# Feed-forward pipeline rework: right operands one step ahead, plain products for part of the last pair, weight staging moved into the phase pools

A Trainium2 kernel in Tile, reviewed for correctness before it was run.

## The reference

~~~python
import math
import jax, jax.numpy as jnp
from jax import lax
import numpy as np
D_MODEL = 2048
BATCH = 1
SEQ = 256
DEPTH = 2
N_MIXERS = 2
N_DIFF_LAYERS = (DEPTH + 1) // 2
N_MLA_LAYERS = DEPTH // 2
DIFF_HEAD_DIM = 128
DIFF_V_DIM = 2 * DIFF_HEAD_DIM
DIFF_HEADS = D_MODEL // DIFF_V_DIM
DIFF_QK_WIDTH = 2 * DIFF_HEADS * DIFF_HEAD_DIM
DIFF_QKV_WIDTH = 2 * DIFF_QK_WIDTH + DIFF_HEADS * DIFF_V_DIM
MLA_HEADS = D_MODEL // 128
MLA_Q_LORA = 512
MLA_KV_LORA = 512
MLA_NOPE_DIM = 128
MLA_ROPE_DIM = 64
MLA_V_DIM = 128
MLA_DOWN_WIDTH = MLA_Q_LORA + MLA_KV_LORA + MLA_ROPE_DIM
ROPE_THETA = 10000.0
def _round_up(n, m):
    return ((n + m - 1) // m) * m
FFN_HIDDEN = _round_up(-(-8 * D_MODEL // 3), 256)
Q_BLOCK = 128
EPS = 1e-6
kernel_name = "hybrid_diffattn_mla_swiglu_sandwich"
def _rmsnorm(x, g):
    xf = x.astype(jnp.float32)
    y = xf * lax.rsqrt(jnp.mean(xf * xf, axis=-1, keepdims=True) + EPS)
    return (y * g.astype(jnp.float32)).astype(x.dtype)
def _seq_blocks(t):
    b, h, s, d = t.shape
    return t.reshape(b, h, s // Q_BLOCK, Q_BLOCK, d).transpose(2, 0, 1, 3, 4)
def _unblock(o):
    nb, b, h, qb, d = o.shape
    return o.transpose(1, 2, 0, 3, 4).reshape(b, h, nb * qb, d)
def _pos_blocks(positions):
    b, s = positions.shape
    return positions.reshape(b, s // Q_BLOCK, Q_BLOCK).transpose(1, 0, 2)
def _causal_mask(blk, s):
    q_idx = blk * Q_BLOCK + jnp.arange(Q_BLOCK)
    k_idx = jnp.arange(s)
    return k_idx[None, :] <= q_idx[:, None]
def _masked_softmax(scores, causal):
    return jax.nn.softmax(jnp.where(causal, scores, -jnp.inf), axis=-1)
def _alibi_slopes(n_heads):
    return jnp.exp2(-8.0 * jnp.arange(1, n_heads + 1, dtype=jnp.float32) / n_heads)
def _rope_tables(positions, dim):
    inv_freq = ROPE_THETA ** (-jnp.arange(0, dim, 2, dtype=jnp.float32) / dim)
    ang = positions.astype(jnp.float32)[..., None] * inv_freq
    return jnp.cos(ang), jnp.sin(ang)
def _apply_rope(x, cos, sin):
    x1, x2 = jnp.split(x, 2, axis=-1)
    cos = cos.astype(x.dtype)
    sin = sin.astype(x.dtype)
    return jnp.concatenate([x1 * cos - x2 * sin, x2 * cos + x1 * sin], axis=-1)
def _diff_attention(h, w_qkv, lam, subln, w_o, positions, layer_idx):
    b, s, _ = h.shape
    H, dk, dv = DIFF_HEADS, DIFF_HEAD_DIM, DIFF_V_DIM
    qkv = h @ w_qkv
    q, k, v = jnp.split(qkv, [DIFF_QK_WIDTH, 2 * DIFF_QK_WIDTH], axis=-1)
    q = q.reshape(b, s, H, 2, dk).transpose(0, 2, 3, 1, 4)
    k = k.reshape(b, s, H, 2, dk).transpose(0, 2, 3, 1, 4)
    v = v.reshape(b, s, H, dv).transpose(0, 2, 1, 3)
    q1, q2 = q[:, :, 0], q[:, :, 1]
    k1, k2 = k[:, :, 0], k[:, :, 1]
    lambda_init = 0.8 - 0.6 * math.exp(-0.3 * layer_idx)
    lf = lam.astype(jnp.float32)
    lam_full = jnp.exp(jnp.sum(lf[0] * lf[1])) - jnp.exp(jnp.sum(lf[2] * lf[3])) + lambda_init
    slopes = _alibi_slopes(H)
    scale = dk ** -0.5
    pos_k = positions.astype(jnp.float32)
    def block(args):
        blk, q1b, q2b, pq = args
        dist = jnp.abs(pq.astype(jnp.float32)[:, :, None] - pos_k[:, None, :])
        bias = -slopes[None, :, None, None] * dist[:, None]
        causal = _causal_mask(blk, s)
        s1 = jnp.einsum('bhqd,bhkd->bhqk', q1b, k1).astype(jnp.float32) * scale + bias
        s2 = jnp.einsum('bhqd,bhkd->bhqk', q2b, k2).astype(jnp.float32) * scale + bias
        p = _masked_softmax(s1, causal) - lam_full * _masked_softmax(s2, causal)
        return jnp.einsum('bhqk,bhkd->bhqd', p.astype(v.dtype), v)
    nb = s // Q_BLOCK
    o = lax.map(block, (jnp.arange(nb), _seq_blocks(q1), _seq_blocks(q2), _pos_blocks(positions)))
    o = _unblock(o)
    o = _rmsnorm(o, subln) * (1.0 - lambda_init)
    o = o.transpose(0, 2, 1, 3).reshape(b, s, H * dv)
    return o @ w_o
def _mla(h, w_down, q_norm, kv_norm, w_uq, w_ukv, w_o, positions):
    b, s, _ = h.shape
    H = MLA_HEADS
    c = h @ w_down
    cq, ckv, k_rope = jnp.split(c, [MLA_Q_LORA, MLA_Q_LORA + MLA_KV_LORA], axis=-1)
    q = (_rmsnorm(cq, q_norm) @ w_uq).reshape(b, s, H, MLA_NOPE_DIM + MLA_ROPE_DIM)
    kv = (_rmsnorm(ckv, kv_norm) @ w_ukv).reshape(b, s, H, MLA_NOPE_DIM + MLA_V_DIM)
    q_nope, q_rope = jnp.split(q, [MLA_NOPE_DIM], axis=-1)
    k_nope, v = jnp.split(kv, [MLA_NOPE_DIM], axis=-1)
    cos, sin = _rope_tables(positions, MLA_ROPE_DIM)
    q_rope = _apply_rope(q_rope, cos[:, :, None], sin[:, :, None])
    k_rope = _apply_rope(k_rope, cos, sin)
    q_nope = q_nope.transpose(0, 2, 1, 3)
    q_rope = q_rope.transpose(0, 2, 1, 3)
    k_nope = k_nope.transpose(0, 2, 1, 3)
    v = v.transpose(0, 2, 1, 3)
    scale = (MLA_NOPE_DIM + MLA_ROPE_DIM) ** -0.5
    def block(args):
        blk, qnb, qrb = args
        causal = _causal_mask(blk, s)
        sc = (jnp.einsum('bhqd,bhkd->bhqk', qnb, k_nope)
              + jnp.einsum('bhqr,bkr->bhqk', qrb, k_rope)).astype(jnp.float32) * scale
        p = _masked_softmax(sc, causal)
        return jnp.einsum('bhqk,bhkd->bhqd', p.astype(v.dtype), v)
    nb = s // Q_BLOCK
    o = lax.map(block, (jnp.arange(nb), _seq_blocks(q_nope), _seq_blocks(q_rope)))
    o = _unblock(o).transpose(0, 2, 1, 3).reshape(b, s, H * MLA_V_DIM)
    return o @ w_o
def _swiglu(h, w_in, w_out):
    g, u = jnp.split(h @ w_in, [FFN_HIDDEN], axis=-1)
    return (jax.nn.silu(g) * u) @ w_out
def setup_inputs(seed: int = 0) -> dict:
    key = jax.random.key(seed)
    ks = jax.random.split(key, 16)
    f32 = jnp.float32
    def dense(k, shape, fan_in):
        return jax.random.normal(k, shape, f32) * fan_in ** -0.5
    def gain(k, shape):
        return 1.0 + 0.02 * jax.random.normal(k, shape, f32)
    x = jax.random.normal(ks[0], (BATCH, SEQ, D_MODEL), f32)
    offset = jax.random.randint(ks[1], (BATCH, 1), 0, 4096, dtype=jnp.int32)
    positions = offset + jnp.arange(SEQ, dtype=jnp.int32)[None, :]
    norm_gains = gain(ks[2], (DEPTH, 4, D_MODEL))
    diff_w_qkv = dense(ks[3], (N_DIFF_LAYERS, D_MODEL, DIFF_QKV_WIDTH), D_MODEL)
    diff_lambda = 0.1 * jax.random.normal(ks[4], (N_DIFF_LAYERS, 4, DIFF_HEAD_DIM), f32)
    diff_subln = gain(ks[5], (N_DIFF_LAYERS, DIFF_V_DIM))
    diff_w_o = dense(ks[6], (N_DIFF_LAYERS, DIFF_HEADS * DIFF_V_DIM, D_MODEL), DIFF_HEADS * DIFF_V_DIM)
    mla_w_down = dense(ks[7], (N_MLA_LAYERS, D_MODEL, MLA_DOWN_WIDTH), D_MODEL)
    mla_q_norm = gain(ks[8], (N_MLA_LAYERS, MLA_Q_LORA))
    mla_kv_norm = gain(ks[9], (N_MLA_LAYERS, MLA_KV_LORA))
    mla_w_uq = dense(ks[10], (N_MLA_LAYERS, MLA_Q_LORA, MLA_HEADS * (MLA_NOPE_DIM + MLA_ROPE_DIM)), MLA_Q_LORA)
    mla_w_ukv = dense(ks[11], (N_MLA_LAYERS, MLA_KV_LORA, MLA_HEADS * (MLA_NOPE_DIM + MLA_V_DIM)), MLA_KV_LORA)
    mla_w_o = dense(ks[12], (N_MLA_LAYERS, MLA_HEADS * MLA_V_DIM, D_MODEL), MLA_HEADS * MLA_V_DIM)
    ffn_w_in = dense(ks[13], (DEPTH, D_MODEL, 2 * FFN_HIDDEN), D_MODEL)
    ffn_w_out = dense(ks[14], (DEPTH, FFN_HIDDEN, D_MODEL), FFN_HIDDEN)
    return {"x": x, "positions": positions, "norm_gains": norm_gains,
            "diff_w_qkv": diff_w_qkv, "diff_lambda": diff_lambda, "diff_subln": diff_subln, "diff_w_o": diff_w_o,
            "mla_w_down": mla_w_down, "mla_q_norm": mla_q_norm, "mla_kv_norm": mla_kv_norm,
            "mla_w_uq": mla_w_uq, "mla_w_ukv": mla_w_ukv, "mla_w_o": mla_w_o,
            "ffn_w_in": ffn_w_in, "ffn_w_out": ffn_w_out}
def reference(x, positions, norm_gains, diff_w_qkv, diff_lambda, diff_subln, diff_w_o,
              mla_w_down, mla_q_norm, mla_kv_norm, mla_w_uq, mla_w_ukv, mla_w_o,
              ffn_w_in, ffn_w_out):
    for i in range(DEPTH):
        g = norm_gains[i]
        hm = _rmsnorm(x, g[0])
        j = i // N_MIXERS
        if i % N_MIXERS == 0:
            y = _diff_attention(hm, diff_w_qkv[j], diff_lambda[j], diff_subln[j], diff_w_o[j], positions, i)
        else:
            y = _mla(hm, mla_w_down[j], mla_q_norm[j], mla_kv_norm[j], mla_w_uq[j], mla_w_ukv[j], mla_w_o[j], positions)
        x = x + _rmsnorm(y, g[1])
        y = _swiglu(_rmsnorm(x, g[2]), ffn_w_in[i], ffn_w_out[i])
        x = x + _rmsnorm(y, g[3])
    return x
_drawn_inputs = setup_inputs
def setup_inputs(seed=0):
    import zlib
    import numpy as np
    out = dict(_drawn_inputs(seed))
    spreads = {}
    factors = {'diff_subln': 2.667, 'mla_q_norm': 8.0, 'mla_kv_norm': 4.625}
    for name, (base, spread) in spreads.items():
        noise = np.random.default_rng([zlib.crc32(name.encode()), seed]).standard_normal(out[name].shape)
        drawn = base * np.exp(spread * noise) if base else spread * noise
        out[name] = __import__('jax').numpy.asarray(drawn.astype(out[name].dtype))
    for name, factor in factors.items():
        out[name] = (out[name] * factor).astype(out[name].dtype)
    return out
~~~

## The kernel before

This version passed the check below.

Parts that the change does not touch are left out, as marked.

~~~python
import math
from contextlib import ExitStack
import concourse.bass as bass
import concourse.tile as tile
from concourse import mybir
from concourse.masks import make_identity
from concourse._compat import with_exitstack
F32 = mybir.dt.float32
F32R = mybir.dt.float32r
BF16 = mybir.dt.bfloat16
I32 = mybir.dt.int32
AF = mybir.ActivationFunctionType
ALU = mybir.AluOpType
AX = mybir.AxisListType
P = 128
SEQ = 256
NT = SEQ // P
D = 2048
KC = D // P
CW = 512
NCG = D // CW
FFN = 5632
NBLK = FFN // CW
EPS = 1e-6
DIFF_HEADS = 8
MLA_HEADS = 16
LAMBDA_INIT = 0.8 - 0.6 * math.exp(-0.3 * 0)
MASKED = -1e30
MAGIC = 12582912.0
TWO_PI_A = 6.28125
TWO_PI_B = 0.0019350051879882812
TWO_PI_C = 2.0 * math.pi - TWO_PI_A - TWO_PI_B
PI_BELOW = 3.1415925
@with_exitstack
def trunk_kernel(ctx: ExitStack, tc: tile.TileContext, a: dict):
    nc = tc.nc
    PSUM = bass.MemoryType.PSUM
    const = ctx.enter_context(tc.tile_pool(name="const", bufs=1))
    xpool = ctx.enter_context(tc.tile_pool(name="xpool", bufs=1))
    mid = ctx.enter_context(tc.tile_pool(name="mid", bufs=5))
    ypool = ctx.enter_context(tc.tile_pool(name="ypool", bufs=1))
    wst = ctx.enter_context(tc.tile_pool(name="wst", bufs=2))
    whi = ctx.enter_context(tc.tile_pool(name="whi", bufs=6))
    wlo = ctx.enter_context(tc.tile_pool(name="wlo", bufs=6))
    gp = ctx.enter_context(tc.tile_pool(name="gp", bufs=3))
    small = ctx.enter_context(tc.tile_pool(name="small", bufs=4))
    sb = ctx.enter_context(tc.tile_pool(name="sb", bufs=2))
    tr = ctx.enter_context(tc.tile_pool(name="tr", bufs=2, space=PSUM))
    mm = sba = wr = wp = None
    def attention_pools(stack):
        nonlocal mm, sba
        sba = stack.enter_context(tc.tile_pool(name="sba", bufs=2))
        mm = stack.enter_context(tc.tile_pool(name="mm", bufs=6, space=PSUM))
    def ffn_pools(stack):
        nonlocal mm, wr, wp
        wr = stack.enter_context(tc.tile_pool(name="wr", bufs=3))
        mm = stack.enter_context(tc.tile_pool(name="mm", bufs=4, space=PSUM))
        wp = stack.enter_context(tc.tile_pool(name="wp", bufs=2, space=PSUM))
    def load_split(src, shape, loads=1, parts=1):
        w = wst.tile([P] + shape, F32, tag="w", name="w")
        n = shape[0] // loads
        for i in range(loads):
            nc.sync.dma_start(w[:, i * n : (i + 1) * n], src[:, i * n : (i + 1) * n])
        return split_weight(w, shape, parts)
    def split_weight(w, shape, parts=1):
        both = []
        half = shape[0] // 2
        for h in range(2):
            hi = whi.tile([P, half] + shape[1:], F32R, tag="whi", name="whi")
            lo = wlo.tile([P, half] + shape[1:], F32R, tag="wlo", name="wlo")
            n = half // parts
            for i in range(parts):
                c = slice(i * n, (i + 1) * n)
                split_to(hi[:, c], lo[:, c], w[:, h * half + i * n : h * half + (i + 1) * n])
            both += [(hi[:, i], lo[:, i]) for i in range(half)]
        return both
    def mm3(out, lhs, rhs, first, last, more=False):
        lh, ll = lhs
        rh, rl = rhs
        nc.tensor.matmul(out, lh, rh, start=first, stop=False, skip_group_check=more)
        nc.tensor.matmul(out, lh, rl, start=False, stop=False, skip_group_check=more)
        nc.tensor.matmul(out, ll, rh, start=False, stop=last, skip_group_check=more)
    def split_to(hi, lo, src):
        nc.scalar.copy(hi, src)
        nc.vector.tensor_tensor(lo, src, hi.bitcast(F32), op=ALU.subtract)
    def transpose_split(hi, lo, src, gain):
        pt = tr.tile([P, CW], F32, tag="tr", name="pt")
        for j in range(4):
            nc.tensor.transpose(pt[:, j * P : (j + 1) * P], src[:, j * P : (j + 1) * P], ident)
        ptv = pt.rearrange("p (k t) -> p k t", k=4)
        if gain is None:
            split_to(hi, lo, ptv)
            return
        xg = sb.tile([P, 4, P], F32, tag="xn", name="xg")
        nc.vector.tensor_tensor(xg, ptv, gain.unsqueeze(2).broadcast_to([P, 4, P]), op=ALU.mult)
        split_to(hi, lo, xg)
    def rsqrt_mean(ss, n, name):
        ms = small.tile([P, 1], F32, tag="ms", name="ms")
        nc.gpsimd.tensor_scalar(ms, ss, 1.0 / n, EPS, op0=ALU.mult, op1=ALU.add)
        r = small.tile([P, 1], F32, tag=name, name=name)
        nc.gpsimd.tensor_tensor(r, ms, mhalf, op=ALU.pow)
        return r
    def gain_piece(row, cg):
        g = gp.tile([P, CW], F32, tag="g", name="g")
        nc.sync.dma_start(g, row[cg * CW : (cg + 1) * CW].partition_broadcast(P))
        return g
    def sumsq(src, out):
        junk = sb.tile([P, CW], BF16, tag="junk", name="junk", bufs=1)
# ... lines 109 to 112 left out
    def later(after, step):
        pending.append((clock[0] + after, len(pending), step))
    def tick(us):
        clock[0] += us
        while True:
            due = sorted(e for e in pending if e[0] <= clock[0] + 1e-6)
            if not due:
                return
            pending[pending.index(due[0])] = (math.inf, 0, None)
            due[0][2]()
    gT = const.tile([P, 72], F32, name="gT")
    ident = const.tile([P, P], F32, name="ident")
    make_identity(nc, ident)
    mhalf = const.tile([P, 1], F32, name="mhalf")
    nc.gpsimd.memset(mhalf, -0.5)
    x = xpool.tile([P, NT, D], F32, tag="x", name="x")
    xTh = xpool.tile([P, KC, SEQ], F32R, tag="xTh", name="xTh")
    xTl = xpool.tile([P, KC, SEQ], F32R, tag="xTl", name="xTl")
# ... lines 131 to 139 left out
    def first_rstd():
        ss0 = small.tile([P, NT, NCG], F32, tag="ss", name="ss0")
        ones = sba.tile([P, P], F32, tag="krT", bufs=1, name="ones")
        nc.vector.memset(ones, 1.0)
        pt = tr.tile([P, CW], F32, tag="tr", name="ptr")
        rows = []
        for t in range(NT):
            for cg in range(NCG):
                sumsq(x[:, t, cg * CW : (cg + 1) * CW], ss0[:, t, cg : cg + 1])
            sst = small.tile([P, 1], F32, tag="sst", name="sst")
            nc.vector.reduce_sum(sst, ss0[:, t, :], axis=AX.X)
            r = rsqrt_mean(sst, D, "r0")
            rr = sba.tile([P, P], F32, tag="o", name="rr")
            nc.vector.tensor_scalar(rr, ones, r, None, op0=ALU.mult)
            nc.tensor.transpose(pt[:, t * P : (t + 1) * P], rr, ident)
            rows.append(r)
        cols = sb.tile([P, 2, SEQ], F32, tag="t2k", bufs=4, name="rcols")
        nc.vector.tensor_scalar(cols[:, 0, :], pt[:, :SEQ], float(P) ** -0.5, None, op0=ALU.mult)
        nc.vector.tensor_copy(cols[:, 1, :], pt[:, :SEQ])
        return rows, cols
    causal, ndist = [], []
    posq = const.tile([P, NT], F32, name="posq")
    subln = const.tile([P, 2 * P], F32, name="subln")
    coef = const.tile([P, 2], F32, name="coef")
    def attention_tables():
        posk_i = sb.tile([P, SEQ], I32, tag="xn", name="posk_i")
        nc.sync.dma_start(posk_i, a["positions"][0].partition_broadcast(P))
        posq_i = const.tile([P, NT], I32, name="posq_i")
# ... lines 168 to 171 left out
        posk = sb.tile([P, SEQ], F32, tag="xn", name="posk")
        nc.vector.tensor_copy(posk, posk_i)
        nc.vector.tensor_copy(posq, posq_i)
        for t in range(NT):
            c = const.tile([P, P * (t + 1)], F32, name=f"causal{t}")
# ... lines 177 to 180 left out
            )
            causal.append(c)
        for t in range(NT):
            nk = P * (t + 1)
            d = const.tile([P, nk], F32, name=f"ndist{t}")
            nc.vector.tensor_scalar(d, posk[:, :nk], posq[:, t : t + 1], None, op0=ALU.subtract)
            nc.vector.scalar_tensor_tensor(d, d, -1.0, d, op0=ALU.mult, op1=ALU.min)
            nc.vector.tensor_tensor(d, d, causal[t], op=ALU.add)
            ndist.append(d)
        nc.sync.dma_start(subln, a["diff_subln"][0].partition_broadcast(P))
        nc.vector.tensor_scalar(subln, subln, 1.0 - LAMBDA_INIT, None, op0=ALU.mult)
        ld = sb.tile([P, 2, 2, P], F32, tag="xn", name="ld")
        nc.sync.dma_start(
            ld.rearrange("p a b d -> p (a b d)"), a["diff_lambda"][0].rearrange("r d -> (r d)").partition_broadcast(P)
        )
        lp = sb.tile([P, 2, P], F32, tag="xn", name="lp")
        nc.vector.tensor_tensor(lp, ld[:, :, 0, :], ld[:, :, 1, :], op=ALU.mult)
        ls = small.tile([P, 2], F32, tag="ls", name="ls")
        nc.vector.reduce_sum(ls, lp, axis=AX.X)
        le = small.tile([P, 2], F32, tag="le", name="le")
        nc.scalar.activation(le, ls, AF.Exp)
        nc.vector.memset(coef[:, 0:1], 1.0)
        nc.vector.scalar_tensor_tensor(
            coef[:, 1:2], le[:, 1:2], -LAMBDA_INIT, le[:, 0:1], op0=ALU.add, op1=ALU.subtract
        )
    def trailing(n):
        return [(pc, t) for t in range(NT) for pc in range(n)]
    def post(y, ss, t, rstd_name, gi, hi, lo, layer_out=None):
        sst = small.tile([P, 1], F32, tag="sst", name="sst")
        nc.vector.reduce_sum(sst, ss[:, t, :], axis=AX.X)
        ry = rsqrt_mean(sst, D, "ry")
        if layer_out is None:
            ss2 = small.tile([P, NCG], F32, tag="ss2", name="ss2")
        for cg in range(NCG):
            xs = x[:, t, cg * CW : (cg + 1) * CW]
            nc.vector.scalar_tensor_tensor(xs, y[:, t, cg * CW : (cg + 1) * CW], ry, xs, op0=ALU.mult, op1=ALU.add)
            if layer_out is not None:
                nc.sync.dma_start(layer_out[t * P : (t + 1) * P, cg * CW : (cg + 1) * CW], xs)
                continue
# ... lines 220 to 222 left out
            sumsq(xs, ss2[:, cg : cg + 1])
        if layer_out is not None:
            return None
        sst2 = small.tile([P, 1], F32, tag="sst2", name="sst2")
        nc.vector.reduce_sum(sst2, ss2, axis=AX.X)
        return rsqrt_mean(sst2, D, rstd_name)
    def out_proj(name, oT, i, first_tokens):
        y = ypool.tile([P, NT, D], F32, tag="y", name="y")
        ss = small.tile([P, NT, NCG], F32, tag="ss", name="ss")
        def evac(ps, t, cg, g):
            sumsq(ps, ss[:, t, cg : cg + 1])
            nc.vector.tensor_tensor(y[:, t, cg * CW : (cg + 1) * CW], ps, g, op=ALU.mult)
        def products(pss, cg, pcs):
            for pc in pcs:
                piece = load_split(a[name][cg, pc], [4, CW])
                for t in range(NT):
                    o_piece(pss[t], oT, piece, pc, t)
                tick(5.5)
        def sums():
            return [mm.tile([P, CW], F32, tag="mm", name="ps") for _ in range(NT)]
        pss = [sums(), sums()]
        for cg in range(2):
            products(pss[cg], cg, range(3))
        for cg in range(2):
            g = gain_piece(a["norm_gains"][i, 1], cg)
            products(pss[cg], cg, [3])
            for t in range(NT):
                evac(pss[cg][t], t, cg, g)
        ps = sums()
        products(ps, 2, range(4))
        g = gain_piece(a["norm_gains"][i, 1], 2)
        for t in range(NT):
            evac(ps[t], t, 2, g)
        ps = sums()
        g = gain_piece(a["norm_gains"][i, 1], 3)
        pieces = [load_split(a[name][3, pc], [4, CW]) for pc in range(4)]
        for pc, t in trailing(4):
            if (pc, t) == (3, 1):
                first_tokens(y, ss)
            o_piece(ps[t], oT, pieces[pc], pc, t)
            if pc == 3:
                evac(ps[t], t, 3, g)
        return y, ss
    def o_piece(ps, oT, piece, pc, t):
        for k in range(4):
            kc = pc * 4 + k
            oh, ol = oT[kc // 8]
            ts_ = slice(t * P, (t + 1) * P)
            mm3(
                ps, (oh[:, kc % 8, ts_], ol[:, kc % 8, ts_]), piece[k],
                kc == 0, kc == KC - 1,
            )
    def x_piece(ps, piece, kcs, t, n=None):
        for k, kc in enumerate(kcs):
            ts_ = slice(t * P, (t + 1) * P)
            mm3(ps, (xTh[:, kc, ts_], xTl[:, kc, ts_]), piece[k], kc == 0, kc == KC - 1)
    def diff_attention():
        oT = [
            (
                mid.tile([P, 8, SEQ], F32R, tag="mid", name="oTh"),
                mid.tile([P, 8, SEQ], F32R, tag="mid", name="oTl"),
# ... lines 284 to 286 left out
        heads = ypool.tile([P, 2, 8, SEQ], F32, tag="y", name="heads")
        vs = None
        for h in range(DIFF_HEADS):
            if h % 2 == 0:
                vs = heads[:, h // 2 % 2, 4:8, :].rearrange("p (t c) d -> p t (c d)", t=NT)
                pss = [mm.tile([P, CW], F32, tag="mm", name="ps") for _ in range(NT)]
                for pc in range(4):
                    if h == 0:
                        first_chunk(pc)
                    piece = load_split(a["wv"][h // 2, pc], [4, CW], *((4, 2) if h == pc == 0 else ()))
                    for t in range(NT):
                        x_piece(pss[t], piece, range(pc * 4, pc * 4 + 4), t)
                    if h == 0 and pc == 2:
                        attention_tables()
                    if h == 0 and pc == 3:
                        rows, cols = first_rstd()
                    if pc == 3:
                        for t in range(NT):
                            nc.scalar.mul(vs[:, t, :], pss[t], rows[t])
                    tick(5.5)
            qk = []
            for w in range(2):
                for s in range(2):
                    wt = load_split(a["wqk"][h, w, s], [KC, P])
                    ps = mm.tile([P, CW], F32, tag="mm", name="ps")
                    for kc in range(KC):
                        mm3(
                            ps[:, :SEQ], wt[kc], (xTh[:, kc, :], xTl[:, kc, :]),
                            kc == 0, kc == KC - 1,
                        )
                    qT = heads[:, h % 2, w * 2 + s, :]
                    nc.vector.tensor_tensor(qT, ps[:, :SEQ], cols[:, w, :], op=ALU.mult)
                    qk.append(qT)
                    tick(5.5)
            diff_head(h, qk[0:2], qk[2:4], vs[:, :, (h % 2) * 2 * P : (h % 2 + 1) * 2 * P], oT[h // 4])
        return oT
    def diff_head(h, qT, kT, v, oT):
        sc, pT, o = {}, {}, {}
        def scores():
            for t in range(NT):
                nk = P * (t + 1)
                ps = mm.tile([P, CW], F32, tag="mm", name="ps_s")
                for s in range(2):
                    nc.tensor.matmul(
                        ps[:, s * nk : (s + 1) * nk], qT[s][:, t * P : (t + 1) * P], kT[s][:, :nk],
                        start=True, stop=True,
                    )
                c = sba.tile([P, 2, nk], F32, tag=f"sc{t}", name="sc")
                nc.vector.scalar_tensor_tensor(
                    c, ndist[t].unsqueeze(1).broadcast_to([P, 2, nk]), 2.0 ** (-8.0 * (h + 1) / DIFF_HEADS),
                    ps[:, : 2 * nk].rearrange("p (s k) -> p s k", s=2), op0=ALU.mult, op1=ALU.add,
                )
                nm = small.tile([P, 2], F32, tag="nm", name="nm")
                nc.vector.tensor_reduce(nm, c, axis=AX.X, op=ALU.max, negate=True)
                l = small.tile([P, 2], F32, tag="l", name="l")
                for s in range(2):
# ... lines 343 to 345 left out
                r = small.tile([P, 2], F32, tag="r", name="r")
                nc.vector.reciprocal(r, l)
                nc.vector.tensor_tensor(r, r, coef, op=ALU.mult)
                nc.vector.tensor_scalar(c[:, 1, :], c[:, 1, :], r[:, 1:2], None, op0=ALU.mult)
                nc.vector.scalar_tensor_tensor(
                    c[:, 0, :], c[:, 0, :], r[:, 0:1], c[:, 1, :], op0=ALU.mult, op1=ALU.add
                )
                sc[t] = c
        def transposes():
            pt = tr.tile([P, CW], F32, tag="tr", name="pt")
            for t in range(NT):
                for kb in range(t + 1):
                    at = t + kb
                    nc.tensor.transpose(pt[:, at * P : (at + 1) * P], sc[t][:, 0, kb * P : (kb + 1) * P], ident)
            pT[0] = sba.tile([P, 3 * P], F32, tag="pT", name="pT")
            nc.scalar.copy(pT[0], pt[:, : 3 * P])
        def values():
            for t in range(NT):
                po = mm.tile([P, CW], F32, tag="mm", name="po")
                for kb in range(t + 1):
                    at = t + kb
                    nc.tensor.matmul(
                        po[:, : 2 * P], pT[0][:, at * P : (at + 1) * P], v[:, kb, :], start=kb == 0, stop=kb == t
                    )
                so = small.tile([P, 1], F32, tag="so", name="so")
                sumsq(po[:, : 2 * P], so)
                ro = rsqrt_mean(so, 2 * P, "ro")
                o[t] = sba.tile([P, 2 * P], F32, tag="o", name="o")
                nc.vector.scalar_tensor_tensor(o[t], po[:, : 2 * P], ro, subln, op0=ALU.mult, op1=ALU.mult)
        def output():
            c = 2 * (h % 4)
            pt = tr.tile([P, CW], F32, tag="tr", name="pt")
            for t in range(NT):
                for j in range(2):
                    at = 2 * j + t
                    nc.tensor.transpose(pt[:, at * P : (at + 1) * P], o[t][:, j * P : (j + 1) * P], ident)
            split_to(oT[0][:, c : c + 2, :], oT[1][:, c : c + 2, :], pt.rearrange("p (k t) -> p k t", k=2))
        later(5.5, scores)
# ... lines 384 to 386 left out
    PAIRS = [(b, b + 1) for b in range(0, NBLK - 1, 2)]
    def ffn(i, rstd, second_tokens, first_tokens, aside=None):
        win, wout = a[f"win{i}"], a[f"wout{i}"]
        y = ypool.tile([P, NT, D], F32, tag="y", name="y")
        ss = small.tile([P, NT, NCG], F32, tag="ss", name="ss")
        def block_in(blk, hidden):
            ps = {}
            for m in range(2):
                for t in range(NT):
                    ps[m, t] = mm.tile([P, CW], F32, tag="mm", name="ps")
                pieces = []
                for pc in range(4):
                    pieces.append(load_split(win[blk, m, pc], [4, CW]))
                    if blk or m:
                        for t in range(NT):
                            x_piece(ps[m, t], pieces[-1], range(pc * 4, pc * 4 + 4), t)
                        yield
                if not (blk or m):
                    for t in range(NT):
                        if t == 1:
                            second_tokens()
                        for pc in range(4):
                            x_piece(ps[m, t], pieces[pc], range(pc * 4, pc * 4 + 4), t)
            hs = []
            for t in range(NT):
                sg = sb.tile([P, CW], F32, tag="t2k", bufs=4, name="sg")
                nc.scalar.activation(sg, ps[0, t], AF.Silu, scale=rstd[t])
                h = sb.tile([P, CW], F32, tag="t2k", bufs=4, name="h")
                nc.vector.scalar_tensor_tensor(h, ps[1, t], rstd[t], sg, op0=ALU.mult, op1=ALU.mult)
                hs.append(h)
            for t in (1, 0):
                pt = tr.tile([P, CW], F32, tag="tr", name="pt")
                for j in range(4):
                    nc.tensor.transpose(pt[:, j * P : (j + 1) * P], hs[t][:, j * P : (j + 1) * P], ident)
                hidden(t, pt.rearrange("p (k t) -> p k t", k=4))
        def parts(name):
            both = mid.tile([P, 2, 2, 4, P], F32R, tag="mid", name=name)
            return [(both[:, j, 0], both[:, j, 1]) for j in range(2)]
        def split_part(part, src):
            split_to(part[0], part[1], src)
            return part
        def pair_operands():
            X, raw = {}, {}
            def first(t, pt):
                if t == 1:
                    raw[0] = sb.tile([P, 4, P], F32, tag="xn", name="h21")
                    nc.scalar.copy(raw[0], pt)
                    return
                X["A11"], X["S3"] = parts("A11_S3")
                split_part(X["A11"], pt)
                raw[1] = sb.tile([P, 4, P], F32, tag="xn", name="h11")
                nc.scalar.copy(raw[1], pt)
                s3 = sb.tile([P, 4, P], F32, tag="t2k", bufs=4, name="s3")
                nc.vector.tensor_tensor(s3, raw[1], raw[0], op=ALU.subtract)
                split_part(X["S3"], s3)
            def second(t, pt):
                if t == 1:
                    X["S1"], X["S2"] = parts("S1_S2")
                    X["A22"], X["A12"] = parts("A22_A12")
                    nc.vector.tensor_tensor(raw[0], pt, raw[0], op=ALU.subtract)
                    split_part(X["A22"], pt)
                    split_part(X["S1"], raw[0])
                    nc.vector.scalar_tensor_tensor(
                        raw[1], raw[0], -1.0, raw[1], op0=ALU.mult, op1=ALU.subtract
                    )
                    split_part(X["S2"], raw[1])
                    return
                X["S4"], _ = parts("S4")
                split_part(X["A12"], pt)
                nc.vector.scalar_tensor_tensor(raw[1], pt, -1.0, raw[1], op0=ALU.mult, op1=ALU.subtract)
                split_part(X["S4"], raw[1])
            return X, first, second
        def single_operands():
            A = {}
            def hidden(t, pt):
                A[t] = parts("h")[0]
                split_part(A[t], pt)
            return A, hidden
        def product(ps, lhs, rhs, more=False):
            for k in range(4):
                mm3(ps, (lhs[0][:, k], lhs[1][:, k]), rhs[k], not more and k == 0, k == 3, more)
        def unit(pair, X, cgs, first):
            (b1, b2), (n1, n2) = pair, cgs
            def raw(blk, cg):
                w = wr.tile([P, 4, CW], F32, tag="r", name="wr")
                nc.sync.dma_start(w, wout[blk, cg])
                return w
            def split(w):
                return split_weight(w, [4, CW])
            def add(into, w):
                nc.vector.tensor_tensor(into, into, w, op=ALU.add)
            def sums():
                return wp.tile([P, CW], F32, tag="wp", name="wp")
            def ys(t, cg):
                return y[:, t, cg * CW : (cg + 1) * CW]
            def gather(t, cg, ps, sign, fresh=False):
                if fresh:
                    nc.scalar.mul(ys(t, cg), ps, sign)
                else:
                    op = ALU.add if sign > 0 else ALU.subtract
                    nc.vector.tensor_tensor(ys(t, cg), ys(t, cg), ps, op=op)
            t1 = raw(b1, n1)
            pa = sums()
            product(pa, X["A11"], split(t1))
            gather(0, n1, pa, 1.0, first)
            yield
            t3 = raw(b1, n2)
            add(t1, t3)
            pc = sums()
            product(pc, X["S1"], split(t1))
            gather(1, n2, pc, -1.0, first)
            yield
            b22 = raw(b2, n2)
            add(t1, b22)
            product(pa, X["S2"], split(t1), more=True)
            gather(0, n2, pa, -1.0, first)
            yield
            product(pc, X["S4"], split(b22), more=True)
            gather(0, n2, pc, -1.0)
            yield
            add(t3, b22)
            product(pa, X["S3"], split(t3), more=True)
            gather(1, n2, pa, -1.0)
            yield
            b21 = raw(b2, n1)
            pc = sums()
            product(pc, X["A12"], split(b21))
            gather(0, n1, pc, 1.0)
            yield
            add(t1, b21)
            product(pa, X["A22"], split(t1), more=True)
            gather(1, n1, pa, 1.0, first)
            yield
        def plain_piece(ps, A, piece, t):
            product(ps, A[t], piece)
        def evac(ps, t, cg, g):
            ys = y[:, t, cg * CW : (cg + 1) * CW]
            yt = sb.tile([P, CW], F32, tag="t2k", bufs=4, name="yt")
            nc.vector.tensor_tensor(yt, ps, ys, op=ALU.add)
            sumsq(yt, ss[:, t, cg : cg + 1])
            nc.vector.tensor_tensor(ys, yt, g, op=ALU.mult)
        def drain(steps):
            for _ in steps:
                pass
        steps = iter(())
        waiting = None
        for blk in range(NBLK):
            if blk == NBLK - 1:
                A, hidden = single_operands()
            elif blk % 2 == 0:
                X, hidden, second = pair_operands()
            else:
                hidden = second
            for _ in block_in(blk, hidden):
                next(steps, None)
            drain(steps)
            if blk == 2 and aside is not None:
                aside()
            if blk % 2 == 1:
                waiting = (PAIRS[blk // 2], X, blk == 1)
                steps = unit(waiting[0], waiting[1], (0, 1), waiting[2])
            elif waiting is not None:
                steps = unit(waiting[0], waiting[1], (2, 3), waiting[2])
        last = NBLK - 1
        gains = {cg: gain_piece(a["norm_gains"][i, 3], cg) for cg in range(2)}
        next(steps)
        next(steps)
        piece = load_split(wout[last, 0], [4, CW])
        for t in range(NT):
            ps = mm.tile([P, CW], F32, tag="mm", name="ps")
            plain_piece(ps, A, piece, t)
            evac(ps, t, 0, gains[0])
        drain(steps)
        late = []
        for cg in range(1, NCG):
            if cg not in gains:
                gains[cg] = gain_piece(a["norm_gains"][i, 3], cg)
            piece = load_split(wout[last, cg], [4, CW])
            pool, tag = (mm, "mm") if cg < 3 else (wp, "wp")
            late.append((cg, piece, [pool.tile([P, CW], F32, tag=tag, name="ps") for _ in range(NT)]))
        for t in range(NT):
            for cg, piece, pss in late:
                if t == 1 and cg == NCG - 1:
                    first_tokens(y, ss)
                plain_piece(pss[t], A, piece, t)
                evac(pss[t], t, cg, gains[cg])
        return y, ss
    def rope_tables():
        invf = const.tile([P, 32], F32, name="invf")
# ... lines 576 to 578 left out
        for t in range(NT):
            ang = small.tile([P, 32], F32, tag="ang", name="ang")
            nc.vector.tensor_scalar(ang, invf, posq[:, t : t + 1], None, op0=ALU.mult)
            kf = small.tile([P, 32], F32, tag="kf", name="kf")
            nc.vector.tensor_scalar(kf, ang, 1.0 / (2.0 * math.pi), MAGIC, op0=ALU.mult, op1=ALU.add)
            nc.vector.tensor_scalar(kf, kf, -MAGIC, None, op0=ALU.add)
            for c in (TWO_PI_A, TWO_PI_B, TWO_PI_C):
                nc.vector.scalar_tensor_tensor(ang, kf, -c, ang, op0=ALU.mult, op1=ALU.add)
            nc.vector.tensor_scalar(ang, ang, PI_BELOW, -PI_BELOW, op0=ALU.min, op1=ALU.max)
            sin = const.tile([P, 32], F32, name=f"sin{t}")
            nc.scalar.activation(sin, ang, AF.Sin)
            half = small.tile([P, 32], F32, tag="kf", name="half")
            nc.scalar.activation(half, ang, AF.Sin, scale=0.5)
            cos = const.tile([P, 32], F32, name=f"cos{t}")
            nc.vector.tensor_tensor(cos, half, half, op=ALU.mult)
            nc.vector.tensor_scalar(cos, cos, -2.0, 1.0, op0=ALU.mult, op1=ALU.add)
            sinq = const.tile([P, 32], F32, name=f"sinq{t}")
            nc.vector.tensor_scalar(sinq, sin, qscale, None, op0=ALU.mult)
            cosq = const.tile([P, 32], F32, name=f"cosq{t}")
            nc.vector.tensor_scalar(cosq, cos, qscale, None, op0=ALU.mult)
            tables.append((sin, cos, sinq, cosq))
        return tables
    def rope(dst, src, sin, cos, n):
        s = sin.unsqueeze(1).broadcast_to([P, n, 32])
        c = cos.unsqueeze(1).broadcast_to([P, n, 32])
        x1, x2 = src[:, :, 0:32], src[:, :, 32:64]
        t1 = sba.tile([P, 8, 32], F32, tag="o", name="t1")
        t2 = sba.tile([P, 8, 32], F32, tag="pT", name="t2")
        nc.vector.tensor_tensor(t1[:, :n], x1, c, op=ALU.mult)
        nc.vector.tensor_tensor(t2[:, :n], x2, s, op=ALU.mult)
        nc.vector.tensor_tensor(dst[:, :, 0:32], t1[:, :n], t2[:, :n], op=ALU.subtract)
        t3 = sba.tile([P, 8, 32], F32, tag="o", name="t3")
        t4 = sba.tile([P, 8, 32], F32, tag="pT", name="t4")
        nc.vector.tensor_tensor(t3[:, :n], x2, c, op=ALU.mult)
        nc.vector.tensor_tensor(t4[:, :n], x1, s, op=ALU.mult)
        nc.vector.tensor_tensor(dst[:, :, 32:64], t3[:, :n], t4[:, :n], op=ALU.add)
    def mla(rstd, tables, second_tokens):
        qscale = float(P + 64) ** -0.5
        cols = [0, 364, 726, 1088]
        c = [mid.tile([P, 1088], F32, tag="mid", name="c") for _ in range(NT)]
        cT2 = ypool.tile([P, 2, 8, SEQ], F32R, tag="y", name="cT2")
        cT = (cT2[:, 0], cT2[:, 1])
        def latent(t, at):
            src = c[t][:, at * CW : (at + 1) * CW]
            so = small.tile([P, 1], F32, tag="so", name="so")
            sumsq(src, so)
            r = rsqrt_mean(so, CW, "rc")
            cn = sb.tile([P, CW], F32, tag="xn", name="cn")
            nc.vector.tensor_scalar(cn, src, r, None, op0=ALU.mult)
            ks = slice(at * 4, at * 4 + 4)
            ts_ = slice(t * P, (t + 1) * P)
            transpose_split(cT[0][:, ks, ts_], cT[1][:, ks, ts_], cn, gT[:, 64 + at * 4 : 68 + at * 4])
        for j in range(3):
            n = cols[j + 1] - cols[j]
            pss = [mm.tile([P, CW], F32, tag="mm", name="ps") for _ in range(NT)]
            pieces = []
            for pc in range(4):
                pieces.append(load_split(a[f"wdown{j}"][pc], [4, n]))
                if j == 1:
                    for t in range(NT):
                        x_piece(pss[t][:, :n], pieces[-1], range(pc * 4, pc * 4 + 4), t)
            for t in range(NT):
                if j == 0 and t == 1:
                    second_tokens()
                if j != 1:
# ... lines 644 to 651 left out
        v = xpool.tile([P, NT, D], F32, tag="xTh", name="v")
        qr2 = xpool.tile([P, 2, 8, SEQ], F32, tag="xTl", name="qr2")
        qr = [qr2[:, e] for e in range(2)]
        for e in range(2):
            z = slice(64, 128) if e == 0 else slice(0, 64)
            nc.vector.memset(qr[e][z], 0.0)
        def c_piece(ps, piece, at, t, n):
            for k in range(4):
                ts_ = slice(t * P, (t + 1) * P)
# ... lines 661 to 665 left out
        for t in range(NT):
            for cg in range(2):
                ps = mm.tile([P, CW], F32, tag="mm", name="ps")
                c_piece(ps, vp[cg], 0, t, CW)
                nc.scalar.copy(v[:, t, cg * CW : (cg + 1) * CW], ps)
        for cg in range(2, 4):
            piece = load_split(a["wuv"][cg], [4, CW])
            for t in range(NT):
                ps = mm.tile([P, CW], F32, tag="mm", name="ps")
                c_piece(ps, piece, 0, t, CW)
                nc.scalar.copy(v[:, t, cg * CW : (cg + 1) * CW], ps)
        krT = sba.tile([P, SEQ], F32, tag="krT", name="krT", bufs=1)
        ptk = tr.tile([P, CW], F32, tag="tr", name="ptk")
        for t in range(NT):
            sin, cos, sinq, cosq = tables[t]
            kr = sb.tile([P, 2, 64], F32, tag="xn", name="kr")
# ... lines 682 to 686 left out
        for cg in range(2):
            piece = load_split(a["wuqr"][cg], [4, CW])
            qrs = []
            for t in range(NT):
                sin, cos, sinq, cosq = tables[t]
                ps = mm.tile([P, CW], F32, tag="mm", name="ps")
                c_piece(ps, piece, 1, t, CW)
                qro = sb.tile([P, 8, 64], F32, tag="xn", name="qro")
                rope(qro, ps.rearrange("p (h d) -> p h d", d=64), sinq, cosq, 8)
                pt = tr.tile([P, CW], F32, tag="tr", name="pt")
# ... lines 697 to 703 left out
        oT = [
            (
                mid.tile([P, 8, SEQ], F32R, tag="mid", name="oTh"),
                mid.tile([P, 8, SEQ], F32R, tag="mid", name="oTl"),
# ... lines 708 to 710 left out
        def up(wt, hh, at):
            ps = mm.tile([P, CW], F32, tag="mm", name="ps")
# ... lines 713 to 718 left out
        for hg in range(4):
            wq = load_split(a["wuqn"][hg], [4, 4, P])
            wk = load_split(a["wukn"][hg], [4, 4, P])
            for pr in range(2):
                qn = sb.tile([P, 2, SEQ], F32, tag="t2k", bufs=4, name="qn")
                kn = sb.tile([P, 2, SEQ], F32, tag="t2k", bufs=4, name="kn")
# ... lines 725 to 734 left out
    def mla_pair(hp, qn, kn, qr, krT, v, oT):
        sc, pT = {}, {}
        def scores():
            for t in range(NT):
                nk = P * (t + 1)
                ps = mm.tile([P, CW], F32, tag="mm", name="ps_s")
# ... lines 741 to 745 left out
                c = sba.tile([P, 2, nk], F32, tag=f"sc{t}", name="sc")
# ... lines 747 to 750 left out
                nm = small.tile([P, 2], F32, tag="nm", name="nm")
                nc.vector.tensor_reduce(nm, c, axis=AX.X, op=ALU.max, negate=True)
                l = small.tile([P, 2], F32, tag="l", name="l")
# ... lines 754 to 757 left out
                r = small.tile([P, 2], F32, tag="r", name="r")
# ... lines 759 to 762 left out
        def transposes():
            for e in range(2):
                pt = tr.tile([P, CW], F32, tag="tr", name="pt")
# ... lines 766 to 771 left out
                pT[e] = sba.tile([P, 3 * P], F32, tag="pT", name="pT")
                nc.vector.tensor_copy(pT[e], pt[:, : 3 * P])
        def values():
            for e in range(2):
                head = hp * 2 + e
                po = mm.tile([P, CW], F32, tag="mm", name="po")
# ... lines 778 to 786 left out
    def boundary(gi):
        seen = []
        def first_tokens(y, ss):
            nonlocal xTh, xTl
            xTh = xpool.tile([P, KC, SEQ], F32R, tag="xTh", name="xTh")
            xTl = xpool.tile([P, KC, SEQ], F32R, tag="xTl", name="xTl")
# ... lines 793 to 851 left out
def kernel(**inputs):
# ... lines 853 to 856 left out
    for name, v in _layout(inputs).items():
        arrays[f"in_{name}"] = v
        aps[name] = nc.dram_tensor(f"in_{name}", v.shape, mybir.dt.from_np(v.dtype), kind="ExternalInput").ap()
    aps["out"] = nc.dram_tensor("out_0", (SEQ, D), F32, kind="ExternalOutput").ap()
# ... lines 861 to 865 left out
~~~

## The change

The change keeps TensorE fed through the feed-forward layer by preparing each Winograd-style right operand one step before its product, through `right(k)` and `ahead`. The last block pair now runs column groups 0 and 1 as a seven-product unit and groups 2 and 3 as ordinary products accumulated in the transpose banks, all interleaved with the final block's input projection, so little work remains after the last block. The weight staging pool moves into the per-phase pools so that attention can have three buffers while the feed-forward phase keeps two. The last column group of the output projection starts both token tiles on piece 0, which frees that piece's split buffers earlier.

~~~diff
--- before.py
+++ after.py
@@ -38,23 +38,24 @@
     const = ctx.enter_context(tc.tile_pool(name="const", bufs=1))
     xpool = ctx.enter_context(tc.tile_pool(name="xpool", bufs=1))
     mid = ctx.enter_context(tc.tile_pool(name="mid", bufs=5))
     ypool = ctx.enter_context(tc.tile_pool(name="ypool", bufs=1))
-    wst = ctx.enter_context(tc.tile_pool(name="wst", bufs=2))
     whi = ctx.enter_context(tc.tile_pool(name="whi", bufs=6))
     wlo = ctx.enter_context(tc.tile_pool(name="wlo", bufs=6))
     gp = ctx.enter_context(tc.tile_pool(name="gp", bufs=3))
     small = ctx.enter_context(tc.tile_pool(name="small", bufs=4))
     sb = ctx.enter_context(tc.tile_pool(name="sb", bufs=2))
     tr = ctx.enter_context(tc.tile_pool(name="tr", bufs=2, space=PSUM))
-    mm = sba = wr = wp = None
+    mm = sba = wst = wr = wp = None
     def attention_pools(stack):
-        nonlocal mm, sba
+        nonlocal mm, sba, wst
+        wst = stack.enter_context(tc.tile_pool(name="wst", bufs=3))
         sba = stack.enter_context(tc.tile_pool(name="sba", bufs=2))
         mm = stack.enter_context(tc.tile_pool(name="mm", bufs=6, space=PSUM))
     def ffn_pools(stack):
-        nonlocal mm, wr, wp
+        nonlocal mm, wst, wr, wp
         wr = stack.enter_context(tc.tile_pool(name="wr", bufs=3))
+        wst = stack.enter_context(tc.tile_pool(name="wst", bufs=2))
         mm = stack.enter_context(tc.tile_pool(name="mm", bufs=4, space=PSUM))
         wp = stack.enter_context(tc.tile_pool(name="wp", bufs=2, space=PSUM))
     def load_split(src, shape, loads=1, parts=1):
         w = wst.tile([P] + shape, F32, tag="w", name="w")
@@ -202,10 +203,8 @@
         nc.vector.memset(coef[:, 0:1], 1.0)
         nc.vector.scalar_tensor_tensor(
             coef[:, 1:2], le[:, 1:2], -LAMBDA_INIT, le[:, 0:1], op0=ALU.add, op1=ALU.subtract
         )
-    def trailing(n):
-        return [(pc, t) for t in range(NT) for pc in range(n)]
     def post(y, ss, t, rstd_name, gi, hi, lo, layer_out=None):
         sst = small.tile([P, 1], F32, tag="sst", name="sst")
         nc.vector.reduce_sum(sst, ss[:, t, :], axis=AX.X)
         ry = rsqrt_mean(sst, D, "ry")
@@ -255,9 +254,9 @@
             evac(ps[t], t, 2, g)
         ps = sums()
         g = gain_piece(a["norm_gains"][i, 1], 3)
         pieces = [load_split(a[name][3, pc], [4, CW]) for pc in range(4)]
-        for pc, t in trailing(4):
+        for pc, t in [(0, 0), (0, 1)] + [(pc, t) for t in range(NT) for pc in range(1, 4)]:
             if (pc, t) == (3, 1):
                 first_tokens(y, ss)
             o_piece(ps[t], oT, pieces[pc], pc, t)
             if pc == 3:
@@ -406,8 +405,9 @@
                         if t == 1:
                             second_tokens()
                         for pc in range(4):
                             x_piece(ps[m, t], pieces[pc], range(pc * 4, pc * 4 + 4), t)
+            yield
             hs = []
             for t in range(NT):
                 sg = sb.tile([P, CW], F32, tag="t2k", bufs=4, name="sg")
                 nc.scalar.activation(sg, ps[0, t], AF.Silu, scale=rstd[t])
@@ -424,9 +424,9 @@
             return [(both[:, j, 0], both[:, j, 1]) for j in range(2)]
         def split_part(part, src):
             split_to(part[0], part[1], src)
             return part
-        def pair_operands():
+        def pair_operands(whole):
             X, raw = {}, {}
             def first(t, pt):
                 if t == 1:
                     raw[0] = sb.tile([P, 4, P], F32, tag="xn", name="h21")
@@ -442,17 +442,19 @@
             def second(t, pt):
                 if t == 1:
                     X["S1"], X["S2"] = parts("S1_S2")
                     X["A22"], X["A12"] = parts("A22_A12")
+                    X["S4"], X["A21"] = parts("S4_A21")
+                    if whole:
+                        split_part(X["A21"], raw[0])
                     nc.vector.tensor_tensor(raw[0], pt, raw[0], op=ALU.subtract)
                     split_part(X["A22"], pt)
                     split_part(X["S1"], raw[0])
                     nc.vector.scalar_tensor_tensor(
                         raw[1], raw[0], -1.0, raw[1], op0=ALU.mult, op1=ALU.subtract
                     )
                     split_part(X["S2"], raw[1])
                     return
-                X["S4"], _ = parts("S4")
                 split_part(X["A12"], pt)
                 nc.vector.scalar_tensor_tensor(raw[1], pt, -1.0, raw[1], op0=ALU.mult, op1=ALU.subtract)
                 split_part(X["S4"], raw[1])
             return X, first, second
@@ -484,40 +486,68 @@
                     nc.scalar.mul(ys(t, cg), ps, sign)
                 else:
                     op = ALU.add if sign > 0 else ALU.subtract
                     nc.vector.tensor_tensor(ys(t, cg), ys(t, cg), ps, op=op)
-            t1 = raw(b1, n1)
-            pa = sums()
-            product(pa, X["A11"], split(t1))
-            gather(0, n1, pa, 1.0, first)
+            w = {}
+            def right(k):
+                if k == 0:
+                    w["t"] = raw(b1, n1)
+                elif k == 1:
+                    w["u"] = raw(b1, n2)
+                    add(w["t"], w["u"])
+                elif k == 2:
+                    w["b22"] = raw(b2, n2)
+                    add(w["t"], w["b22"])
+                elif k == 3:
+                    return split(w["b22"])
+                elif k == 4:
+                    add(w["u"], w["b22"])
+                    return split(w["u"])
+                elif k == 5:
+                    w["b21"] = raw(b2, n1)
+                    return split(w["b21"])
+                else:
+                    add(w["t"], w["b21"])
+                return split(w["t"])
+            ahead = right(0)
             yield
-            t3 = raw(b1, n2)
-            add(t1, t3)
-            pc = sums()
-            product(pc, X["S1"], split(t1))
-            gather(1, n2, pc, -1.0, first)
-            yield
-            b22 = raw(b2, n2)
-            add(t1, b22)
-            product(pa, X["S2"], split(t1), more=True)
-            gather(0, n2, pa, -1.0, first)
-            yield
-            product(pc, X["S4"], split(b22), more=True)
-            gather(0, n2, pc, -1.0)
-            yield
-            add(t3, b22)
-            product(pa, X["S3"], split(t3), more=True)
-            gather(1, n2, pa, -1.0)
-            yield
-            b21 = raw(b2, n1)
-            pc = sums()
-            product(pc, X["A12"], split(b21))
-            gather(0, n1, pc, 1.0)
-            yield
-            add(t1, b21)
-            product(pa, X["A22"], split(t1), more=True)
-            gather(1, n1, pa, 1.0, first)
-            yield
+            for k, left in enumerate(("A11", "S1", "S2", "S4", "S3", "A12", "A22")):
+                now, ahead = ahead, right(k + 1) if k < 6 else None
+                if k == 0:
+                    pa = sums()
+                elif k in (1, 5):
+                    pc = sums()
+                ps, more = (pc, k == 3) if k in (1, 3, 5) else (pa, k > 0)
+                product(ps, X[left], now, more)
+                if k == 0:
+                    gather(0, n1, ps, 1.0, first)
+                elif k == 1:
+                    gather(1, n2, ps, -1.0, first)
+                elif k == 2:
+                    gather(0, n2, ps, -1.0, first)
+                elif k == 3:
+                    gather(0, n2, ps, -1.0)
+                elif k == 4:
+                    gather(1, n2, ps, -1.0)
+                elif k == 5:
+                    gather(0, n1, ps, 1.0)
+                else:
+                    gather(1, n1, ps, 1.0, first)
+                yield
+        def plain_unit(pair, X, cgs):
+            for cg in cgs:
+                pss = [tr.tile([P, CW], F32, tag="tr", name="ps") for _ in range(NT)]
+                for at, blk in enumerate(pair):
+                    piece = load_split(wout[blk, cg], [4, CW])
+                    for t in range(NT):
+                        lhs = X[f"A{t + 1}{at + 1}"]
+                        for k in range(4):
+                            mm3(pss[t], (lhs[0][:, k], lhs[1][:, k]), piece[k], at == k == 0, at == 1 and k == 3)
+                    if at == 1:
+                        for t in range(NT):
+                            ys = y[:, t, cg * CW : (cg + 1) * CW]
+                            nc.vector.tensor_tensor(ys, ys, pss[t], op=ALU.add)
+                    yield
         def plain_piece(ps, A, piece, t):
             product(ps, A[t], piece)
         def evac(ps, t, cg, g):
             ys = y[:, t, cg * CW : (cg + 1) * CW]
@@ -527,50 +557,57 @@
             nc.vector.tensor_tensor(ys, yt, g, op=ALU.mult)
         def drain(steps):
             for _ in steps:
                 pass
-        steps = iter(())
-        waiting = None
+        steps = plain = iter(())
+        pair = X = None
         for blk in range(NBLK):
             if blk == NBLK - 1:
                 A, hidden = single_operands()
+                plain = plain_unit(pair, X, (2, 3))
             elif blk % 2 == 0:
-                X, hidden, second = pair_operands()
+                before = pair, X
+                X, hidden, second = pair_operands(blk == NBLK - 3)
             else:
                 hidden = second
-            for _ in block_in(blk, hidden):
+            if blk > 1 and blk % 2 == 1:
+                steps = unit(*before, (2, 3), blk == 3)
+                next(steps)
+            elif blk > 1:
+                steps = unit(*((pair, X) if blk == NBLK - 1 else before), (0, 1), blk == 2)
+                next(steps)
+            for n, _ in enumerate(block_in(blk, hidden)):
                 next(steps, None)
-            drain(steps)
+                if n % 2 == 1:
+                    next(plain, None)
+                if n == 7:
+                    drain(steps)
+                    drain(plain)
+                    if blk == NBLK - 1:
+                        ahead = load_split(wout[blk, 0], [4, CW])
             if blk == 2 and aside is not None:
                 aside()
             if blk % 2 == 1:
-                waiting = (PAIRS[blk // 2], X, blk == 1)
-                steps = unit(waiting[0], waiting[1], (0, 1), waiting[2])
-            elif waiting is not None:
-                steps = unit(waiting[0], waiting[1], (2, 3), waiting[2])
+                pair = PAIRS[blk // 2]
         last = NBLK - 1
-        gains = {cg: gain_piece(a["norm_gains"][i, 3], cg) for cg in range(2)}
-        next(steps)
-        next(steps)
-        piece = load_split(wout[last, 0], [4, CW])
-        for t in range(NT):
-            ps = mm.tile([P, CW], F32, tag="mm", name="ps")
-            plain_piece(ps, A, piece, t)
-            evac(ps, t, 0, gains[0])
-        drain(steps)
         late = []
-        for cg in range(1, NCG):
-            if cg not in gains:
-                gains[cg] = gain_piece(a["norm_gains"][i, 3], cg)
-            piece = load_split(wout[last, cg], [4, CW])
-            pool, tag = (mm, "mm") if cg < 3 else (wp, "wp")
-            late.append((cg, piece, [pool.tile([P, CW], F32, tag=tag, name="ps") for _ in range(NT)]))
-        for t in range(NT):
-            for cg, piece, pss in late:
+        for cg in range(NCG):
+            g = gain_piece(a["norm_gains"][i, 3], cg)
+            piece = ahead if cg == 0 else load_split(wout[last, cg], [4, CW])
+            pool, tag = (wp, "wp") if cg == 2 else (mm, "mm")
+            pss = [pool.tile([P, CW], F32, tag=tag, name="ps") for _ in range(NT)]
+            if cg == 0:
+                for t in range(NT):
+                    plain_piece(pss[t], A, piece, t)
+                    evac(pss[t], t, cg, g)
+            else:
+                late.append((cg, piece, pss, g))
+        for t in range(NT):
+            for cg, piece, pss, g in late:
                 if t == 1 and cg == NCG - 1:
                     first_tokens(y, ss)
                 plain_piece(pss[t], A, piece, t)
-                evac(pss[t], t, cg, gains[cg])
+                evac(pss[t], t, cg, g)
         return y, ss
     def rope_tables():
         invf = const.tile([P, 32], F32, name="invf")
         nc.sync.dma_start(invf, a["invf"].partition_broadcast(P))
~~~

## The check

The check is the build for the chip, then a run in the instruction-level simulator with its race detector on. The run must end, and the outputs must be finite and agree with the reference within bounds. The ways it can end:

A. it passes
B. a data race: two accesses to the same memory (SBUF, PSUM or DRAM) that nothing orders, a PSUM bank conflict among them
C. a semaphore race: a wait that different increments can meet, or an increment or clear that is not ordered with a wait and can change what the wait sees
D. deadlock or hang: instructions wait on each other for ever, whether the build finds the cycle, the simulator stops, or the run times out
E. NaN or inf turns up in an output or on the way
F. wrong values: finite, but they differ from the reference by more than the check allows
G. a read of memory that was never written or still holds another tile's data, or an access out of bounds
H. the build refuses the kernel: no space, an operand or instruction that the hardware rules do not allow, or a check of the builder such as low-precision accumulation
I. the chip stops the program with an error

## The review, before the run

**Generator counts.** For `blk >= 1`, `block_in` yields 4 + 4 + 1 = 9 times (n = 0..8). Block 0 yields 5 times, with empty iterators.
- `unit` yields once after `right(0)`, then seven times. `next(steps)` before the block takes the first, and n = 0..6 take k = 0..6. The drain at n == 7 finds nothing left.
- `plain_unit` yields 2 groups × 2 blocks = 4 times, taken at n = 1, 3, 5, 7.
- Both are therefore finished before n = 8 resumes into `hidden`. `ahead` is always set in block 10.

**Coverage.** `before = pair, X` is taken at blocks 2, 4, 6 and 8. Pairs 0 to 3 run groups (0,1) at those blocks and (2,3) at 3, 5, 7 and 9. Block 10 runs pair (8,9) with `(pair, X)`, and block 10's own product follows in the tail. Fresh writes of `y` come at `blk == 2` for groups 0,1 and `blk == 3` for 2,3, so `plain_unit` adds to initialised data.

**Algebra.** `w["t"]` goes B11, +B12, +B22, +B21, and `w["u"]` becomes B12+B22. Order, signs and `more` flags match the old seven products. The in-place adds in `right(k + 1)` run before product k, but that product reads the split tiles. The add is a WAR against the earlier reads of its tile, which Tile orders.

**A21.** `split_part(X["A21"], raw[0])` precedes the in-place subtraction from `raw[0]`. `whole` is true only for block 8, whose X is the only one `plain_unit` reads. `A{t+1}{at+1}` matches token tile and block. In other pairs the A21 half is neither written nor read.

**whi/wlo, 6 slots, 2 per piece.** Code order is U0, W0, use W0, U1, use U0, W1, and so on. In blocks 1 to 10, at most two pieces have later uses at any split, including the extra `plain_unit` piece. In the tail, group 0 is consumed before groups 1 to 3 take all six slots. `out_proj` still loads four pieces first; piece 3 waits only on the (0,0) and (0,1) products, now issued first.

**wr, 3 slots.** t, u and b22 fill them. b21 comes after `right(4)`, the last read of u and b22. The next unit's t has the other freed slot.

**mid, 5 slots.** A pair holds four and the next pair's A11_S3 takes the fifth. The other three are first written in `second`, after the (2,3) unit has ended. In block 10, `A[1]` takes the free slot and `A[0]` one from the pair, whose readers come earlier in the code.

**PSUM.** tr 2 + mm 4 + wp 2 = 8 banks. `plain_unit` holds both tr banks from n = 1 to 3 and again from 5 to 7; no transpose is written then, since block 10's transposes follow n = 8. Each accumulator has its own bank and starts with `at == k == 0`, so no first-matmul clear hits another group; the Trainium skill's PSUM page describes that bank-wide clear. Tail mm tiles: six over four slots, with group 0 evacuated first. wp is empty when group 2 takes it.

**SBUF.** The feed-forward phase is unchanged at 24 + 16 = 40 KiB. Attention now has 24 KiB of wst plus about 12 KiB of visible sba tags (sc0 2, sc1 4, pT 3, o 2, krT 1), below 40. Each stage tile is loaded and split inside `load_split`, so none outlives its pool. Reuse across phases resembles the earlier sba-to-wr reuse.

**Other.** gp: four gains over three slots, the first released before the fourth. `first_tokens` still follows every token-0 evacuation in both places. Plain products replace a Strassen step, so rounding should not worsen.

**Least trust.** `plain_unit` holding both tr banks, and the left-out lines: a remaining call to `trailing`, a `wst` use outside the phases, or further sba tags beyond the space left would break the build. Nothing visible suggests any of these.

Chances: A 90%, B 1%, C 0.5%, D 3%, E 0.5%, F 2%, G 1%, H 1.5%, I 0.5%.
Forecast: A.

## The result

The version passed the check. It also gave the right result on a Trainium2 chip.

## Which parts matter

Each of these was run through the same check:

- the change without its part at lines 42 to 51 (from `wst = ctx.enter_context(tc.tile_pool(name="wst", bufs=2))`) of the kernel before: was refused by the build ("AssertionError: assertion failed: !self.released /   line 899, in kernel: trunk_kernel(tc, aps) /   line 851, in trunk_kernel: out_proj("wo1", mla(rstd, tables, second_before), 1, first)")
- the change without its part at lines 55 to 207 (from `nonlocal mm, wr, wp`) of the kernel before: was refused by the build ("AssertionError: assertion failed: !self.released /   line 847, in trunk_kernel: ffn(0, rstd, second_before, first[0], lambda: tables.extend(rope_tables())) /   line 579, in ffn: for n, _ in enumerate(block_in(blk, hidden)):")

## Why

**Staging pool.** `load_split` reads `wst` when it is called: `w = wst.tile([P] + shape, F32, tag="w", name="w")`. Both phase openers now bind a live pool, one through `nonlocal mm, sba, wst` and the other through `nonlocal mm, wst, wr, wp`. The two runs with a part left out settle this place.
- Without the attention part, which also keeps the kernel-wide `wst` for the first attention phase, the build stopped with `assertion failed: !self.released` under `mla(rstd, tables, second_before)`. There the feed-forward opener had rebound `wst` to its own pool, and the second attention phase did not rebind it.
- Without the feed-forward part, the same assertion came under `ffn(0, rstd, second_before, first[0], ...`, because `wst` still named the attention pool.

In the visible code the space also fits. Feed-forward keeps 24 KiB of `wr` and 16 KiB of `wst`. Attention takes 24 KiB of `wst` and about 12 KiB of visible `sba` tags.

**One step ahead.** `now, ahead = ahead, right(k + 1) if k < 6 else None` can update `w["t"]` or `w["u"]` in place before product k. That is safe because `now` holds split copies, so product k does not read the tile that the add updates. At most the piece in `now` and the new one are live together, 4 of the 6 `whi` slots. Splitting the raw tiles only at the product would have let the add change the operand first, giving wrong values (not run).

**Ends of the generators.** From block 1 on, `block_in` yields nine times. `unit` needs one step before the block and seven at n = 0..6. `plain_unit` needs four, at n = 1, 3, 5 and 7. Both are exhausted before `hidden` runs. This protects two resources.
- `mid` has five slots: four for the pair and one for the next pair's `A11_S3`. The other three tiles are first written in `second`, after the last products that read the old pair.
- `tr` has two banks, and in each column group `plain_unit` holds both from its first matmuls to `nc.vector.tensor_tensor(ys, ys, pss[t], op=ALU.add)`.

If block 10's transposes stood between the two steps of one column group, they would need a bank whose release comes later in the code, and the accumulator would be the holder. That risks a deadlock (not run).

**Saved operand.** `split_part(X["A21"], raw[0])` stands above the in-place subtraction that turns `raw[0]` into S1. With those two swapped, the plain products would use a difference in place of A21, finite and wrong (not run). `whole` is true only for block 8, the one pair that `plain_unit` reads.

**Coverage.** Pairs 0 to 3 run groups 0,1 at blocks 2, 4, 6, 8 and groups 2,3 at blocks 3, 5, 7, 9. Pair (8,9) runs both kinds in block 10. Fresh writes come at `blk == 2` and `blk == 3`, so later adds read initialised `y`.

**Tail.** In code order, group 0 is multiplied and evacuated before groups 1 to 3 load. Those three fill all six `whi` slots and all three `gp` slots. Putting group 0 into `late` as well would need eight `whi` tiles and four gains, more than the pools hold at once; whether the scheduler would still find an order was not run.

**Not settled.** Only the pool parts were left out separately. That the rest holds as a whole is shown by the pass; the reasons above come from counting in the code. Whether the new `yield` or the new order in `out_proj` is needed for correctness was not run. The version before passed with the old order.

## On a chip

The result states that this version also gave the right values on a Trainium2 chip, so that question is closed for the runs made. By the PSUM page of the Trainium skill, one group clearing another's accumulate bits gives wrong numbers with no error on the chip, so a comparison of values is what would show it. Nothing shown gives a time, so the gain in speed stays open.

## The review in hindsight

The forecast was right. The deciding step was "Both are therefore finished before n = 8 resumes into `hidden`", reached by counting 9 yields against 1 + 7 and 4 steps. It closed the `mid` slots and the `tr` banks together, two places where the new interleaving could have locked up. The in-place adds and the order of A21 against the subtraction were also closed by named lines.

One step was thinner than the rest. For the pool move, the review checked that "Each stage tile is loaded and split inside `load_split`, so none outlives its pool". That covers tiles, but not the name `wst`, which must be bound again by both openers before each phase. The two runs with a part left out both broke there. The lines that answer it were in the diff: `nonlocal mm, sba, wst` and `nonlocal mm, wst, wr, wp`, each with its own `wst = stack.enter_context(...)`. The review did list a `wst` use outside the phases among the places of least trust, which is close to that.

## What to carry to other kernels

When a pool moves from the whole kernel into phases, check that every phase that uses its name binds it again. Leaving out the part of the change that holds either binding made the build refuse the kernel with `!self.released`. When generators are interleaved with a main loop, count the yields on both sides and place the last step before the code that needs the same slots or banks. When an operand is prepared a step early, check that the pending product reads a copy and not the buffer being updated.
